# A change to a kernel

A Trainium2 kernel in raw Bass. Each change is traced through the code before it is run; then its result is given, and at the end why.

## The inputs

From the reference program:

~~~python
D_MODEL = 1024
BATCH = 1
SEQ = 512
DEPTH = 1
CHUNK = 64
LEFT_CHUNKS = 8
BAND = LEFT_CHUNKS + 1
EPS = 1e-5
D_FF = 2816
SSD_HEADS = 16
SSD_HEAD_DIM = 64
SSD_INNER = SSD_HEADS * SSD_HEAD_DIM
SSD_GROUPS = 2
SSD_STATE = 128
CONV_WIDTH = 4
CONV_DIM = SSD_INNER + 2 * SSD_GROUPS * SSD_STATE
ATT_HEADS = 8
ATT_HEAD_DIM = 64
ATT_INNER = ATT_HEADS * ATT_HEAD_DIM
MAX_REL = 256
MIX_WIDTH = SSD_INNER + ATT_INNER
PROJ_DIM = SSD_INNER + CONV_DIM + SSD_HEADS + 3 * ATT_INNER
DEPTH_2 = 2
PLE_DIM = 256
N_A_LAYERS = DEPTH_2 // 2
N_B_LAYERS = DEPTH_2 - N_A_LAYERS
GDN_HEADS = 8
GDN_HEAD_DIM = 128
GDN_WIDTH = GDN_HEADS * GDN_HEAD_DIM
GDN_CHUNK = 64
SB_HEADS = 8
SB_HEAD_DIM = 128
SB_WIDTH = SB_HEADS * SB_HEAD_DIM
SB_BLOCK = 128
FFN_HIDDEN = -(-8 * D_MODEL // (3 * 256)) * 256
EPS_2 = 1e-6
_drawn_inputs = setup_inputs
def setup_inputs(seed=0):
    out = dict(first_inputs(seed))
    for name, value in second_inputs(seed + 1).items():
        if name != "x":
            out[name + "_2"] = value
    return out
def setup_inputs(seed=0):
    import zlib
    import numpy as np
    out = dict(_drawn_inputs(seed))
    spreads = {}
    factors = {'ffn1_norm': 3.893,
     'ssd_norm': 3.308,
     'rel_bias': 8.0,
     'ffn2_norm': 6.852,
     'ln_mix_2': 3.123,
     'ln_ffn_2': 3.433,
     'ln_ple_2': 8.0,
     'gdn_norm_2': 5.903,
     'kv_norm_2': 5.655,
     'k_norm_2': 8.0,
     'sb_q_norm_2': 8.0}
    for name, (base, spread) in spreads.items():
        noise = np.random.default_rng([zlib.crc32(name.encode()), seed]).standard_normal(out[name].shape)
        drawn = base * np.exp(spread * noise) if base else spread * noise
        out[name] = __import__('jax').numpy.asarray(drawn.astype(out[name].dtype))
    for name, factor in factors.items():
        out[name] = (out[name] * factor).astype(out[name].dtype)
    return out
~~~

## The kernel

This version passes the check below. Parts that the changes do not touch are left out, as marked.

~~~python
from contextlib import ExitStack, contextmanager
import numpy as np
import concourse.bass as bass
from concourse import mybir
F32, F32R = mybir.dt.float32, mybir.dt.float32r
ALU, ACT, AX = mybir.AluOpType, mybir.ActivationFunctionType, mybir.AxisListType
P = 128
T = 512
NB = T // P
D = 1024
DK = D // P
D_FF = 2816
# ... lines 13 to 20 left out
W_SLOTS, RAW_SLOTS = 4, 2
# ... lines 22 to 25 left out
    plan, at = {}, 0
# ... lines 27 to 36 left out
MASKS = ["ident", "ones", "upper", "strict", "neg_tri", "neg_ones"] + [f"merge{b}" for b in LEVELS]
# ... lines 38 to 46 left out
        self.bank = 0
# ... lines 48 to 53 left out
        self.mids = 0
# ... lines 55 to 60 left out
        at = (self.unit, self.bank, self.group)
# ... lines 62 to 67 left out
        at = (self.unit, self.bank, self.group, self.prev_bank, self.squares)
# ... lines 69 to 74 left out
def each(eng, count, body, first=0, begin=0):
    at, end = begin + first, begin + count
# ... lines 77 to 96 left out
FILLS = ((("gate", 0), ("gate", 1), ("gate", 2)), (("gate", 3), ("gate", 4), ("out", 0, 0)),
         (("gate", 5), ("out", 1, 0), ("gate", 6)), (("gate", 7), ("out", 0, 1), ("out", 1, 1)))
AT_MIXER3 = AT_MIXER2 + 41 + FFN_UNITS + 10
SB_FILLS = ((("v", 0), ("v", 1)), (("v", 2), ("v", 3)), (("out", 0, 0), ("out", 1, 0)), (("out", 0, 1), ("out", 1, 1)))
# ... lines 101 to 117 left out
class Chain:
    def __init__(self, eng, sem):
        self.eng, self.sem, self.n, self.turn = eng, sem, 0, 0
    def step(self, ins):
        ins.then_inc(self.sem, 1)
        self.n += 1
    def wait(self):
        self.eng.wait_ge(self.sem, self.turn + self.n)
    def link(self, ins):
        self.step(ins)
        self.wait()
# ... lines 129 to 136 left out
def build(nc, units, x_t, p_t, vectors, constants, rel_table, out_t):
    base = (nc.sbuf_base + 31) // 32 * 32
    limit = nc.sbuf_usable_end
    KB = 1024
    def place(name, at, shape, dtype=F32):
        size = int(np.prod(shape[1:])) * 4
        assert base + at + size <= limit, (name, base + at + size, limit)
        return nc.alloc_sbuf_tensor_at(name, shape, dtype, offset=base + at)
    with ExitStack() as ctx:
        def sem(name):
            return ctx.enter_context(nc.semaphore(name))
# ... lines 148 to 153 left out
        mid_hi = place("mid_hi", 88 * KB, [P, 12, T], F32R)
        mid_lo = place("mid_lo", 112 * KB, [P, 12, T], F32R)
# ... lines 156 to 162 left out
        XG, MID_HI, MID_LO = 56 * KB, 88 * KB, 112 * KB
        M = 152 * KB
        mask = {name: const[:, i, :] for i, name in enumerate(MASKS)}
        ident, ones = mask["ident"], mask["ones"]
# ... lines 167 to 212 left out
        for n_, name in enumerate(("eg", "ao", "em", "at", "tt", "tm", "kb", "vb", "qkt", "kd")):
            gw[name] = [place(f"{name}{j}", MID_HI + (4 * n_ + 2 * j) * KB, [P, NB, P]) for j in range(2)]
        gw["dm"] = [place(f"dm{j}", MID_HI + (44 + 2 * j) * KB, [P, NB, P]) for j in range(2)]
        g_st = [place(f"g_st{j}", 138 * KB + j * 512, [P, P]) for j in range(2)]
        o_sq = [place(f"o_sq{j}", MID_HI + (40 + 2 * j) * KB, [P, T]) for j in range(2)]
        gate_at = (140 * KB, 142 * KB, M + 51 * KB + 256, M + 53 * KB + 256)
        gate2 = [place(f"gate2_{n_}", at, [P, T]) for n_, at in enumerate(gate_at)]
        k3 = place("k3", M, [P, 8, T])
        v3 = place("v3", M + 16 * KB, [P, NB, D])
# ... lines 222 to 227 stand in the diff
        ones_r = place("ones_r", M + 54 * KB, [P, P], F32R)
        n_rs3 = place("n_rs3", MID_LO + 16 * KB, [P, 4, T])
        ps = ctx.enter_context(nc.psum_tensor("ps", [P, 8, T], F32))
        s_const = sem("constants_loaded")
        s_const2 = sem("masks_loaded")
# ... lines 233 to 248 left out
        s_mhi = sem("mid_hi_ready")
        s_mlo = sem("mid_lo_ready")
# ... lines 251 to 273 left out
        def pe_column_layer(pe, w, count, after_first=None, x_hi=x_hi, x_lo=x_lo, sum_after=0):
            n0, b0, g = w.column_layer(count)
# ... lines 276 to 291 left out
        def pe_square_half(pe, w, tiles, rhs, ready):
            n0, b0, g, prev, _ = w.square_layer(tiles // 2)
# ... lines 294 to 312 left out
        def wait_square(eng, layer, units_, m):
            n0, _, _, _, squares = layer
# ... lines 315 to 318 left out
        def act_round(act, i, n):
# ... lines 320 to 322 left out
            nc.scalar.activation(w_hi[:, n % W_SLOTS, :], raw[:, n % RAW_SLOTS, :], ACT.Copy).then_inc(s_whi, 1)
        def act_ahead(act, n0, i, j):
            act_round(act, i, n0 + j + AHEAD)
        def act_prep(act, w, tiles, gain, ready, squares=True, x_hi=x_hi):
            c = COL[gain][0] if gain else None
            for m in tiles:
# ... lines 329 to 331 left out
                if gain:
                    nc.scalar.activation(x_hi[:, m, :], h[:, m, :], ACT.Copy, scale=vec[:, c + m:c + m + 1]).then_inc(s_xhi, 1)
# ... lines 334 to 339 left out
                if gain == "final_mix":
# ... lines 341 to 343 left out
                    nc.scalar.activation(sq2[:, m % 2, :], h[:, m, :], ACT.Square, scale=vec[:, f:f + 1]).then_inc(s_sq2, 1)
        def dve_prep(dve, w, tiles, gain, squares=True, x_hi=x_hi, x_lo=x_lo):
            for m in tiles:
                if gain:
                    c = COL[gain][0] + m
                    dve.wait_ge(s_xhi, w.tiles + 1)
                    nc.vector.scalar_tensor_tensor(out=x_lo[:, m, :], in0=h[:, m, :], scalar=vec[:, c:c + 1],
                                                   in1=x_hi[:, m, :].bitcast(F32), op0=ALU.mult, op1=ALU.subtract).then_inc(s_xlo, 1)
# ... lines 352 to 367 left out
        def act_rstd(act, w, bank, eps):
            act.wait_ge(s_msum, w.norms + 1)
            nc.scalar.activation(rstd[:, :], ps[:, bank, :], ACT.Ln, bias=eps, scale=1.0 / D).then_inc(s_lnv, 1)
            act.wait_ge(s_lnv, w.norms + 1)
            nc.scalar.activation(rstd[:, :], rstd[:, :], ACT.Exp, scale=-0.5).then_inc(s_rstd, 1)
            w.norms += 1
        def pe_ffn(pe, w, sum_after=0):
            for half, tiles in enumerate(HALVES):
# ... lines 376 to 382 left out
                for side in range(2):
                    pe_square_half(pe, w, tiles, lambda k: (mid_hi[:, k, :], mid_lo[:, k, :]),
                                   lambda k: pe.wait_ge(s_mlo, mids + k + 1))
                w.mids += tiles
        def act_ffn(act, w, eps, gain, load_p=None, early=0):
            for half, tiles in enumerate(HALVES):
# ... lines 389 to 397 left out
                def body(i, j):
                    if j >= ahead:
                        act_ahead(act, n0, i, j)
                    pair, done = j // 2 % 2, i * 2 + j // 2
                    if j % 2 == 0:
                        act.wait_ge(s_free, i * 4 + (b0 + j + 5))
                        nc.scalar.activation(ff_gate[:, pair, :], ff_gate[:, pair, :], ACT.Silu).then_inc(s_act1, 1)
                    else:
                        act.wait_ge(s_prod, gated + done + 1)
                        nc.scalar.activation(tile_at(mid_hi, done), ff_up[:, pair, :], ACT.Copy).then_inc(s_mhi, 1)
                each(act, 2 * tiles, body, first=max(1, ahead))
                if half == 1 and load_p is not None:
                    act.wait_ge(s_p, 16 * (w.plo // 2 + 1))
                    for k in range(2):
                        nc.scalar.activation(mid_hi[:, 10 + k, :], p_f[:, k, :], ACT.Copy).then_inc(s_phi, 1)
# ... lines 413 to 421 left out
        def dve_ffn(dve, w, scale, gain, split_p=False):
            for half, tiles in enumerate(HALVES):
# ... lines 424 to 428 left out
                def body(i, j):
                    u, pair, done = i * 4 + j, j // 2 % 2, i * 2 + j // 2
                    dve.wait_ge(s_used, n0 + u + 1)
                    if j % 2 == 0:
                        nc.vector.tensor_tensor(ff_gate[:, pair, :], ps[:, 4 * g + j % 4, :], rstd[:, :], ALU.mult).then_inc(s_free, 1)
# ... lines 434 to 450 left out
        def dve_add_to_h(dve, w, units_, side, scale, gain, prep=True):
# ... lines 452 to 509 left out
        OFF = {0: 4, 1: 8, 2: 7}
        def pairs():
            return [(0, 0), (0, 1), (0, 2), (0, 3), (1, 1), (1, 2), (1, 3), (3, 3), (2, 2), (2, 3)]
        PAIR = {p_: n_ for n_, p_ in enumerate(pairs())}
# ... lines 514 to 521 left out
        def pe_mixer1(pe, w):
# ... lines 523 to 541 left out
            def scores(x):
                rows, p = slice(64 * (x % 2), 64 * (x % 2) + 64), x // 2
                if x:
                    pe.wait_ge(s_sfree, x)
                for ib in range(NB):
                    last = nc.tensor.matmul(score_bank(ib), qk[rows, p, ib * P:(ib + 1) * P], qk[rows, 4 + p, 0:(ib + 1) * P], start=True, stop=True)
                last.then_inc(s_scores, 1)
# ... lines 549 to 558 left out
            def values(p):
                pe.wait_ge(s_pt, 6 * p + 6)
                if p == 0:
                    pe.wait_ge(s_free, b0 + 17)
                else:
                    pe.wait_ge(s_mlo, mids + p)
                for a in range(NB):
                    first = PAIR[a, a]
                    for j in range(2):
                        x = 2 * p + j
                        last = nc.tensor.matmul(ps[64 * j:64 * j + 64, OUT1, a * P:T], v_tok[:, a, 64 * x:64 * x + 64],
                                                at_pt[j][:, first:first + NB - a, :], start=(a == 0), stop=(a == NB - 1))
                last.then_inc(s_o, 1)
            def group_products(g_):
# ... lines 573 to 578 left out
                for m in range(NB):
                    b_block = bc[:, g_, m * P:(m + 1) * P]
                    last = nc.tensor.matmul(ps[:, 0, m * P:(m + 1) * P], b_block, bc[:, 2 + g_, m * P:(m + 1) * P], start=True, stop=True)
                    if m < NB - 1:
                        bk, at = divmod(OFF[m] * P, T)
# ... lines 584 to 640 left out
            def take(stream, count):
                for _ in range(count):
                    next(stream)
# ... lines 644 to 765 left out
        def act_mixer1(act, w, gain):
# ... lines 767 to 773 left out
            def exps(x):
                j = x % 2
                act.wait_ge(s_max, x + 1)
                for ib in range(NB):
                    last = nc.scalar.activation(score_row(j, ib), score_row(j, ib), ACT.Exp,
                                                bias=at_stat[:, j, 0, ib:ib + 1], accum_out=at_stat[:, j, 1, ib:ib + 1])
# ... lines 780 to 800 left out
            def conv_silu(c):
                act.wait_ge(s_conv, c + 1)
                _, dest = conv_tile1(c)
# ... lines 804 to 829 left out
            def decays(x):
# ... lines 831 to 834 left out
                for a in range(NB - 1):
                    for ib in range(a + 1, NB):
                        nc.scalar.activation(decay[:, slot, OFF[a] + ib - a - 1, :], ps[:, bank, ib * P:(ib + 1) * P], ACT.Exp,
                                             bias=bias_c[:, PAIR[a, ib], x:x + 1])
# ... lines 839 to 881 left out
        def dve_mixer1(dve, w, ch, gain):
# ... lines 883 to 896 left out
            def scale(x):
# ... lines 898 to 923 left out
            for m in range(NB):
                cols = slice(m * P, (m + 1) * P)
# ... lines 926 to 975 left out
            def weights(x):
                dve.wait_ge(s_dec, x + 1)
                nc.vector.tensor_tensor(decay[:, x % 4, :, :], decay[:, x % 4, :, :], cb[:, x // 8, :, :], ALU.mult).then_inc(s_m, 1)
# ... lines 979 to 1068 left out
        def pool_mixer1(pool, w, split_to):
            n0, _, _ = w.column_layer(9)
# ... lines 1071 to 1082 left out
        s_nq = sem("qk_normed")
# ... lines 1084 to 1139 left out
        def fill_tasks(p):
            tasks, end = [], 0
# ... lines 1142 to 1146 left out
        TASKS_BEFORE = [sum(len(fill_tasks(q)) for q in range(p)) for p in range(5)]
        PARTS_BEFORE = [3 * sum(item[0] == "out" for q in range(p) for item in FILLS[q]) for p in range(5)]
        def level(p, n, j):
            return (p * 6 + n) * 2 + j + 1
        def step(p, c, j):
            return p * 6 + 2 * c + j + 1
# ... lines 1153 to 1158 left out
        def level_out(j, part, b, c=None, side=None):
            at, n_ = part * 2 * P + (c * 64 if c is not None else 0), 64 if c is not None else 2 * P
            rows = slice(0, P) if side is None else slice(64 * side, 64 * side + 64)
            return ps[rows, LEVEL[j], at:at + n_].rearrange("p (g b) -> p g b", b=b)
        def pe_fill(pe, w, p):
            first = w.unit + 3 * p
            for t, (end, n, item, m) in enumerate(fill_tasks(p)):
                task, unit = TASKS_BEFORE[p] + t, first + n
# ... lines 1167 to 1211 left out
        def pe_mixer2(pe, w):
# ... lines 1213 to 1226 left out
            def products_of_k(p, j):
                x = 2 * p + j
                pe.wait_ge(s_gkb, x + 1)
                for c in range(NB):
                    cols = slice(c * P, (c + 1) * P)
                    last = nc.tensor.matmul(ps[:, SETUP[j], cols], qk2[:, 8 + x, cols], o_sq[j][:, cols], start=True, stop=True)
                last.then_inc(s_gkk, 1)
            def products_of_q(p, j):
                x = 2 * p + j
                pe.wait_ge(s_gin, x + 1)
                for c in range(NB):
                    cols = slice(c * P, (c + 1) * P)
# ... lines 1239 to 1286 left out
            def spare(stream, point):
                for _ in range(PIECES[point]):
                    next(stream)
            for p in range(4):
                stream = pe_fill(pe, w, p)
# ... lines 1292 to 1302 left out
                for n in range(6):
# ... lines 1304 to 1318 left out
                    for j in range(2):
                        x = 2 * p + j
                        if n == 1:
# ... lines 1322 to 1325 left out
                            for c in range(NB):
                                cols = slice(c * P, (c + 1) * P)
                                last = nc.tensor.transpose(ps[:, MOVED[j], cols], v2[:, x, cols], ident)
                            last.then_inc(s_gvt, 1)
                        if n == 2:
                            pe.wait_ge(s_gvb, x + 1)
                            for c in range(NB):
                                cols = slice(c * P, (c + 1) * P)
# ... lines 1334 to 1354 left out
                for j in range(2):
# ... lines 1356 to 1358 left out
                    for c in range(NB):
                        cols = slice(c * P, (c + 1) * P)
# ... lines 1361 to 1367 left out
                for c in range(NB):
                    cols = slice(c * P, (c + 1) * P)
# ... lines 1370 to 1409 left out
        def act_mixer2(act, w, gain):
# ... lines 1411 to 1433 left out
            def norms(b):
# ... lines 1435 to 1437 left out
                scale = (128.0, 128.0 * EPS_2) if b < 2 else (1.0, EPS_2)
# ... lines 1439 to 1479 left out
            first = w.unit
# ... lines 1481 to 1492 left out
            for p in range(4):
                for n in range(6):
# ... lines 1495 to 1513 left out
                    for j in range(2):
# ... lines 1515 to 1524 left out
                        if n == 2:
                            act.wait_ge(s_gcb, 1)
                            act.wait_ge(s_gkt, x + 1)
                            for c in range(NB):
                                cols = slice(c * P, (c + 1) * P)
# ... lines 1530 to 1573 left out
        def dve_mixer2(dve, w, ch, gain):
# ... lines 1575 to 1616 left out
                nc.vector.tensor_tensor(wide(gw["at"][j]), ps[:, SETUP[j], :], wide(gw["dm"][j]), ALU.mult).then_inc(s_gin, 1)
# ... lines 1618 to 1626 left out
            for u in range(N_QKV):
# ... lines 1628 to 1651 left out
                if u == 4:
# ... lines 1653 to 1655 left out
                    for m in range(NB):
                        cols = slice(m * P, (m + 1) * P)
# ... lines 1658 to 1677 left out
            dve.wait_ge(s_nq, 16)
            first, mids = w.unit, w.mids
            def take(p, taken, pieces):
                for t, (end, n, item, m) in enumerate(fill_tasks(p)):
                    if t < taken or end > pieces:
                        continue
                    task, unit = TASKS_BEFORE[p] + t, first + 3 * p + n
                    bank = SPARE[task % 2]
                    if item[0] == "gate":
                        x = item[1]
                        if x >= 4:
                            dve.wait_ge(s_on, x - 3)
                        dve.wait_ge(s_used, unit + 1)
                        nc.vector.tensor_tensor(gate2[x % 4][:, :], ps[:, bank, :], rstd[:, :], ALU.mult).then_inc(s_fill[task % 2], 1)
                        dve.wait_ge(s_fill[task % 2], task // 2 + 1)
                        dve.sem_inc(s_gev, 1)
                    else:
                        if m < 3:
                            parts = PARTS_BEFORE[p] + 3 * sum(other[0] == "out" for other in FILLS[p][:n])
                            dve.wait_ge(s_part, parts + m + 1)
                        else:
                            dve.wait_ge(s_used, unit + 1)
                        tile = 4 * item[1] + m
                        nc.vector.tensor_tensor(h[:, tile, :], ps[:, bank, :], h[:, tile, :], ALU.add).then_inc(s_fill[task % 2], 1)
                    taken = t + 1
                return taken
# ... lines 1704 to 1710 left out
            def out_lo(p, j):
                x = 2 * p + j
                dve.wait_ge(s_mhi, mids + x + 1)
                nc.vector.tensor_tensor(mid2_lo[:, x, :], v2[:, x, :], mid2_hi[:, x, :].bitcast(F32), ALU.subtract).then_inc(s_mlo, 1)
# ... lines 1715 to 1722 left out
            for p in range(4):
                taken = take(p, 0, pieces_to("b"))
                for n in range(6):
# ... lines 1726 to 1729 left out
                    for j in range(2):
# ... lines 1731 to 1734 left out
                        nc.vector.tensor_tensor(upper_half, upper_half, level_out(j, 1, b), ALU.subtract).then_inc(s_gd, 1)
# ... lines 1736 to 1751 left out
                    taken = take(p, taken, pieces_to(f"D{n}"))
# ... lines 1753 to 1758 left out
                for c in range(NB):
                    for j in range(2):
                        x = 2 * p + j
                        if c:
                            dve.wait_ge(s_guu, x + 1)
                            dve.wait_ge(s_gva, step(p, c - 1, j))
                            nc.vector.tensor_tensor(gw["vb"][j][:, c, :], gw["vb"][j][:, c, :], ps[:, LEVEL[j], 0:P], ALU.subtract).then_inc(s_gvn, 1)
                    for j in range(2):
                        x = 2 * p + j
                        if c < NB - 1:
                            dve.wait_ge(s_gop, step(p, c, j))
                            if c == 0:
                                nc.vector.tensor_copy(g_st[j][:, :], ps[:, LEVEL[j], P:2 * P]).then_inc(s_gs, 1)
                            else:
                                dve.wait_ge(s_gs, step(p, c - 1, j))
# ... lines 1774 to 1777 left out
                    taken = take(p, taken, pieces_to(f"s{c}" if c else "uw"))
# ... lines 1779 to 1798 left out
        def pool_mixer2(pool, w, split_to):
            w.column_layer(N_QKV)
            first = w.unit
            split_to(first + AHEAD)
            upper = mask["upper"].rearrange("p (a t) -> p a t", a=1).to_broadcast([P, NB, P])
            pool.wait_ge(s_nq, 16)
# ... lines 1805 to 1809 left out
            for p in range(4):
                for n in range(6):
# ... lines 1812 to 1824 left out
                    if n == 1:
                        split_to(first + AHEAD + 3 * p + 1)
                    if n == 5:
                        split_to(first + AHEAD + 3 * p + 2)
            split_to(first + AHEAD + 12)
# ... lines 1830 to 1833 left out
        def pe_embed(pe, w):
            for side in range(2):
                plo = w.plo
                pe_square_half(pe, w, 2, lambda k: (mid_hi[:, 10 + k, :], mid_lo[:, 10 + k, :]), lambda k: pe.wait_ge(s_plo, plo + k + 1))
# ... lines 1838 to 1841 left out
        def act_embed(act, w, gain):
            w.plo += 2
            for side in range(2):
                layer = w.square_layer(1)
                act_ahead(act, layer[0], 0, 0)
            n0, b0, g = w.column_layer(8)
            act_ahead(act, n0, 0, 0)
            act_rstd(act, w, 4 * (g ^ 1), EPS_2)
            for u in range(8):
                if u:
                    act_ahead(act, n0, 0, u)
                act.wait_ge(s_free, b0 + u + 5)
                nc.scalar.activation(ff_gate[:, u % 2, :], ff_gate[:, u % 2, :], ACT.Sigmoid).then_inc(s_gact, 1)
                if gain is not None:
                    if u:
                        act_prep(act, w, [u - 1], gain, lambda m: act.wait_ge(s_hup, w.hups + m + 1), x_hi=mid_hi)
            if gain is not None:
                act_prep(act, w, [7], gain, lambda m: act.wait_ge(s_hup, w.hups + m + 1), x_hi=mid_hi)
            w.hups += 8
        def dve_embed(dve, w, ch, gain):
# ... lines 1862 to 1870 left out
            for u in range(8):
# ... lines 1872 to 1874 left out
                ch.link(nc.vector.tensor_tensor(ff_gate[:, u % 2, :], ff_gate[:, u % 2, :], p_part[:, u, :], ALU.mult))
                nc.vector.tensor_tensor(h[:, u, :], h[:, u, :], ff_gate[:, u % 2, :], ALU.add).then_inc(s_hup, 1)
                if gain is not None and u:
                    dve_prep(dve, w, [u - 1], gain, x_hi=mid_hi, x_lo=mid_lo)
            if gain is not None:
                dve_prep(dve, w, [7], gain, x_hi=mid_hi, x_lo=mid_lo)
            w.hups += 8
# ... lines 1882 to 1887 stand in the diff
        s_swm = sem("sb_weights_masked")
        s_so = sem("sb_out")
        s_n32 = sem("qk_squares_in_full")
# ... lines 1891 to 1918 stand in the diff
            return t[:, j, :, :].rearrange("p a t -> p (a t)")
        def pe_mixer3(pe, w):
            n0, b0, g = w.column_layer(16)
            assert g == 0
            w.square_layer(4)
            def square_sum(c):
                pe.wait_ge(s_nsq, SUMS + c + 1)
# ... lines 1926 to 1933 left out
            for u in range(16):
                slot = (n0 + u) % W_SLOTS
                t_hi, t_lo = (mid_hi, mid_lo) if u < 8 else (x_hi, x_lo)
# ... lines 1937 to 1959 left out
            for kp in range(4):
# ... lines 1961 to 1963 left out
                for k2 in range(2):
                    k = 2 * kp + k2
                    hi, lo = w_hi[:, slot, k2 * T:(k2 + 1) * T], w_lo[:, slot, k2 * T:(k2 + 1) * T]
                    for m in range(NB):
                        if k == 0:
                            pe.wait_ge(s_free, b0 + 17 + m)
                        t_hi, t_lo = mid_hi[:, k, m * P:(m + 1) * P], mid_lo[:, k, m * P:(m + 1) * P]
                        out = ps[:, m, :]
                        nc.tensor.matmul(out, t_hi, hi, start=(k == 0), stop=False)
                        nc.tensor.matmul(out, t_lo, hi, start=False, stop=False)
                        last = nc.tensor.matmul(out, t_hi, lo, start=False, stop=(k == DK - 1))
                        if k == DK - 1 and m < 3:
                            last.then_inc(s_bank, 1)
                last.then_inc(s_used, 1)
# ... lines 1978 to 1985 stand in the diff
                    if item[0] == "v":
                        for k in range(DK):
                            unit = n0 + 20 + k // 2
                            slot, cols = unit % W_SLOTS, slice(k % 2 * T, (k % 2 + 1) * T)
                            pe.wait_ge(s_wlo, unit + 1)
                            t_hi, t_lo = mid_hi[:, k, m * P:(m + 1) * P], mid_lo[:, k, m * P:(m + 1) * P]
                            nc.tensor.matmul(out, t_hi, w_hi[:, slot, cols], start=(k == 0), stop=False)
                            nc.tensor.matmul(out, t_lo, w_hi[:, slot, cols], start=False, stop=False)
                            last = nc.tensor.matmul(out, t_hi, w_lo[:, slot, cols], start=False, stop=(k == DK - 1))
                            if m == 3 and k % 2 == 1:
                                last.then_inc(s_used, 1)
                            elif m < 3 and k == DK - 1:
                                last.then_inc(s_part, 1)
                            yield
                    else:
                        unit = n0 + 24 + 2 * item[2] + item[1]
                        slot = unit % W_SLOTS
                        pe.wait_ge(s_wlo, unit + 1)
                        for k2 in range(2):
                            x, at = 2 * item[2] + k2, k2 * T + m * P
                            pe.wait_ge(s_mlo, mids + x + 1)
                            hi, lo = w_hi[:, slot, at:at + P], w_lo[:, slot, at:at + P]
                            nc.tensor.matmul(out, hi, mid_hi[:, sb_tile(x), :], start=(k2 == 0), stop=False)
                            nc.tensor.matmul(out, hi, mid_lo[:, sb_tile(x), :], start=False, stop=False)
                            last = nc.tensor.matmul(out, lo, mid_hi[:, sb_tile(x), :], start=False, stop=(k2 == 1))
# ... lines 2011 to 2064 stand in the diff
            w.square_layer(2)
            def out_unit(unit, side, kp, final):
                slot = unit % W_SLOTS
                pe.wait_ge(s_wlo, unit + 1)
                for m, bank in enumerate(SIDES3[side]):
                    if not final and side == 0 and m >= 2:
                        pe.wait_ge(s_mlo, mids + 5 + m)
                    if not final and side == 1 and m >= 2:
                        pe.wait_ge(s_fill[m - 2], TASKS_BEFORE[4] // 2 + 10)
                    for k2 in range(2):
                        x, at = 2 * kp + k2, k2 * T + m * P
                        if m == 0:
                            pe.wait_ge(s_mlo, mids + x + 1)
                        hi, lo = w_hi[:, slot, at:at + P], w_lo[:, slot, at:at + P]
                        out = ps[:, bank, :]
                        nc.tensor.matmul(out, hi, mid_hi[:, sb_tile(x), :], start=(not final and k2 == 0), stop=False)
                        nc.tensor.matmul(out, hi, mid_lo[:, sb_tile(x), :], start=False, stop=False)
                        last = nc.tensor.matmul(out, lo, mid_hi[:, sb_tile(x), :], start=False, stop=(final and k2 == 1))
# ... lines 2083 to 2090 left out
        def act_mixer3(act, w, gain):
            n0, b0, g = w.column_layer(16)
            w.square_layer(4)
            act_ahead(act, n0, 0, 0)
            act_rstd(act, w, 4, EPS_2)
            def square(c):
                act.wait_ge(s_n32, c + 2)
                if c >= 4:
                    act.wait_ge(s_nsum, SUMS + c - 3)
                nc.scalar.activation(n_hi3[:, c % 4, :], n_sq3[:, c % 3, :], ACT.Copy).then_inc(s_nhi, 1)
            def norms(b):
                act.wait_ge(s_nsum, SUMS + 4 * b + 4)
                if b:
                    act.wait_ge(s_nq, SUMS + 4 * b)
                scale = (1.0 / P, EPS_2) if b < 2 else (1.0, P * EPS_2)
                nc.scalar.activation(n_rs3[:, :, :], ps[:, 4:8, :], ACT.Ln, bias=scale[1], scale=scale[0]).then_inc(s_nln, 1)
                act.wait_ge(s_nln, BATCHES + b + 1)
                nc.scalar.activation(n_rs3[:, :, :], n_rs3[:, :, :], ACT.Exp, scale=-0.5).then_inc(s_nrs, 1)
            for u in range(16):
                if u in (6, 10, 14):
                    norms(u // 4 - 1)
                if u:
                    act_ahead(act, n0, 0, u)
                    square(u - 1)
                if u < 4:
                    act_prep(act, w, range(2 * u, 2 * u + 2), "ln_mix1", lambda m: None, squares=False)
            for kp in range(4):
                act_ahead(act, n0, 0, 16 + kp)
                if kp == 0:
                    square(15)
# ... lines 2121 to 2152 stand in the diff
            layers = [w.square_layer(2), w.square_layer(2)]
            act_round(act, 0, n_t + 1 + AHEAD)
            w.mids += 8
            for side in range(2):
                act_round(act, 0, n_t + 2 + side + AHEAD)
                act_prep(act, w, range(4 * side, 4 * side + 4), gain, lambda m: act.wait_ge(s_free, layers[side][1] + m % 4 + 5))
        def dve_mixer3(dve, w, ch, gain):
# ... lines 2160 to 2162 left out
            def normed(b):
                dve.wait_ge(s_nrs, BATCHES + b + 1)
                src, name = (k3, "k_norm") if b < 2 else (q3, "sb_q_norm")
                for t in range(4):
                    m = 4 * (b % 2) + t
                    nc.vector.scalar_tensor_tensor(out=src[:, m, :], in0=src[:, m, :], scalar=vec[:, COL[name][0]:COL[name][0] + 1],
                                                   in1=n_rs3[:, t, :], op0=ALU.mult, op1=ALU.mult).then_inc(s_nq, 1)
            nc.vector.tensor_copy(ones_r[:, :], ones).then_inc(s_n32, 1)
            def square_lo(c):
                dve.wait_ge(s_nhi, c + 1)
                nc.vector.tensor_tensor(n_lo3[:, c % 3, :], n_sq3[:, c % 3, :], n_hi3[:, c % 4, :].bitcast(F32), ALU.subtract).then_inc(s_nsq, 1)
            for u in range(16):
                dest = k3[:, u, :] if u < 8 else q3[:, u - 8, :]
                dve.wait_ge(s_used, n0 + u + 1)
                nc.vector.tensor_tensor(dest, ps[:, u % 4, :], rstd[:, :], ALU.mult).then_inc(s_free, 1)
                if u >= 3:
                    dve.wait_ge(s_nsum, SUMS + u - 2)
# ... lines 2180 to 2187 left out
                    nc.vector.tensor_copy(rcol[:, :], ps[:, 7, 0:NB]).then_inc(s_rcol, 1)
                if u in (7, 11, 15):
                    normed(u // 4 - 1)
            square_lo(15)
            layer = w.square_layer(4)
            dve.wait_ge(s_rcol, 2)
# ... lines 2194 to 2204 stand in the diff
                        dve.wait_ge(s_part, part)
                    elif item[0] == "v":
                        dve.wait_ge(s_used, n0 + 24)
                    else:
                        dve.wait_ge(s_used, n0 + 25 + 2 * item[2] + item[1])
                    if item[0] == "v":
                        nc.vector.tensor_scalar(v3[:, m, T:2 * T], ps[:, SPARE[d], :], rcol[:, m:m + 1], None, ALU.mult).then_inc(s_fill[d], 1)
# ... lines 2212 to 2241 stand in the diff
            for side in range(2):
                layer = w.square_layer(2)
                for m in range(4):
                    if m < 3:
                        dve.wait_ge(s_bank, 3 * layer[4] + m + 1)
                    else:
# ... lines 2248 to 2255 left out
        def _(sp):
            def load(i, n, at=None):
                at = n if at is None else at
# ... lines 2259 to 2262 left out
            for part in range(4):
                rows = slice(2 * part * P, 2 * (part + 1) * P)
                sp.dma_start(h[:, 2 * part:2 * part + 2, :], x_t[rows, :].rearrange("(k p) t -> p k t", p=P)).then_inc(s_x[part], 16)
                if part == 1:
# ... lines 2267 to 2286 left out
            for part in range(4):
                sp.wait_ge(s_hup, 16 + 2 * (part + 1))
                rows = slice(2 * part * P, 2 * (part + 1) * P)
                sp.dma_start(out_t[rows, :].rearrange("(k p) t -> p k t", p=P), h[:, 2 * part:2 * part + 2, :]).then_inc(s_out, 16)
            sp.wait_ge(s_out, 64)
        @block.gpsimd
        def _(pool):
            w = Walk()
            pool_at = [0]
            def split_to(end):
                n0 = pool_at[0]
                def body(i, j):
                    n = n0 + j
                    pool.wait_ge(s_whi, i * 4 + (n + 1))
                    nc.gpsimd.tensor_tensor(w_lo[:, n % W_SLOTS, :], raw[:, n % RAW_SLOTS, :], w_hi[:, n % W_SLOTS, :].bitcast(F32), ALU.subtract).then_inc(s_wlo, 1)
# ... lines 2302 to 2315 left out
        def _(pe):
# ... lines 2317 to 2331 left out
        def _(act):
# ... lines 2333 to 2350 left out
        def _(dve):
# ... lines 2352 to 2372 left out
def kernel(**inputs):
# ... lines 2374 to 2385 left out
    def ffn_units(gate, up, down):
        parts, at = [], 0
        for tiles in HALVES:
            cols = slice(at * P, (at + tiles) * P)
# ... lines 2390 to 2415 left out
        at, n = COL[name]
# ... lines 2417 to 2444 left out
~~~

## The check

Each version is built for the chip and then run in the instruction-level simulator with its race detector on. The run must end, and the outputs must be finite and agree with the reference within bounds. A version can fail by a data race, a semaphore race, a deadlock, NaN or inf, wrong values, a read of memory that it has not written, or a refusal by the build. The simulator fills memory that was never written with NaN and refuses most reads of bytes that still belong to an earlier tile.

## Change 1, to the kernel above

~~~diff
--- before.py
+++ after.py
@@ -222,6 +222,9 @@
         q3 = place("q3", M + 32 * KB, [P, 8, T])
         sb_l = place("sb_l", XG, [P, 2, 10, P])
         sb_sp = place("sb_sp", XG + 10 * KB, [P, 2, 10, P])
+        sb_lo = place("sb_lo", XG + 10 * KB, [P, 2, 10, P], F32R)
+        sb_hi = place("sb_hi", XG + 20 * KB, [P, 2, 10, P], F32R)
+        tri_r = place("tri_r", XG + 30 * KB, [P, 2, P], F32R)
         n_hi3 = place("n_hi3", MID_HI + 16 * KB, [P, 4, T], F32R)
         n_sq3 = place("n_sq3", M + 48 * KB, [P, 3, T])
         n_lo3 = place("n_lo3", M + 48 * KB, [P, 3, T], F32R)
@@ -1882,6 +1885,10 @@
         s_sz = sem("sb_scores")
         s_ssp = sem("sb_softplus")
         s_sln = sem("sb_steps")
+        s_tri = sem("sb_masks_rounded")
+        s_soff = sem("sb_off_weights")
+        s_shi = sem("sb_softplus_hi")
+        s_slo = sem("sb_softplus_lo")
         s_slw = sem("sb_log_weights")
         s_sw = sem("sb_weights")
         s_swc = sem("sb_diagonal_clamped")
@@ -1891,28 +1898,24 @@
         s_nhi = sem("qk_squares_hi")
         SUMS, BATCHES = 16, 4
         SIDES3 = ((1, 2, 0, 3), (4, 5, 6, 7))
-        MAIN3, LATE3 = 12, 14
+        FIRST3 = (6, 5)
+        STEP3 = [(4, 2, 1)] * 6 + [(4, 3, 0), (4, 0, 0)]
+        assert sum(FIRST3) + sum(map(sum, STEP3)) == 64
         def sb_tile(x):
             return 8 + x if x < 4 else x - 4
-        def sb_fill(p):
-            first = TASKS_BEFORE[4] + (2 * p if p < 2 else 4 + 8 * (p - 2))
-            parts = PARTS_BEFORE[4] + (2 * p if p < 2 else 3 + 6 * (p - 2))
-            tasks = []
-            for item in SB_FILLS[p]:
-                if item[0] == "v":
-                    tasks.append((8 * len(tasks) + 8, item, item[1], first + len(tasks), parts + len(tasks) + 1))
-                else:
-                    for m in range(4):
-                        tasks.append((2 * len(tasks) + 2, item, m, first + len(tasks), parts + 3 * item[1] + m + 1))
+        def sb_tasks():
+            tasks, end, parts = [], 0, 0
+            for pair in SB_FILLS:
+                for item in pair:
+                    for m in (item[1],) if item[0] == "v" else range(4):
+                        end += 8 if item[0] == "v" else 2
+                        parts += m < 3
+                        tasks.append((end, item, m, TASKS_BEFORE[4] + len(tasks), PARTS_BEFORE[4] + parts))
             return tasks
-        def sb_pairs():
-            terms = [("neg_tri", 0, 0, NB), ("neg_tri", NB, NB, NB), ("neg_tri", 2 * NB, 2 * NB, 2)]
-            for a in range(NB):
-                for c in range(a + 1, NB):
-                    terms.append(("neg_ones", c, OFF[a] + c - a - 1, 1))
-                    if c < NB - 1:
-                        terms.append(("neg_ones", OFF[c], OFF[a] + c - a, NB - 1 - c))
-            return terms
+        def pieces3(x, part):
+            return sum(FIRST3) + sum(map(sum, STEP3[:x])) + sum(STEP3[x][:part + 1])
+        ROW3 = (0, 4, 8, 7)
+        SUFFIXES = ((0, 0, 0, 4), (0, 4, 4, 4), (0, 8, 8, 2), (1, 4, 1, 3), (1, 8, 2, 2), (1, 7, 3, 1), (1, 8, 5, 2), (1, 7, 6, 1), (1, 7, 9, 1))
         def sb_z(j):
             return ps[:, 3 * j:3 * j + 3, :].rearrange("p a t -> p (a t)")
         def sb_flat(t, j):
@@ -1978,8 +1981,8 @@
                 if kp < 2:
                     square_sum(14 + kp)
             mids = w.mids
-            def fill(p):
-                for end, item, m, task, part in sb_fill(p):
+            def fill():
+                for end, item, m, task, part in sb_tasks():
                     d = task % 2
                     out = ps[:, SPARE[d], :]
                     pe.wait_ge(s_fill[d], task // 2)
@@ -2011,54 +2014,53 @@
                             if k2 == 1:
                                 last.then_inc(s_used if m == 3 else s_part, 1)
                             yield
-            def scores(p, j):
-                x, b = 2 * p + j, 3 * j
-                pe.wait_ge(s_nq, SUMS + (12 if p < 2 else 16))
-                if p:
+            def scores(x):
+                b = 3 * (x % 2)
+                pe.wait_ge(s_nq, SUMS + (12 if x < 4 else 16))
+                if x >= 2:
                     pe.wait_ge(s_mlo, mids + x - 1)
-                for a in range(NB - 1):
-                    bk, at = divmod(b * T + OFF[a] * P, T)
-                    nc.tensor.matmul(ps[:, bk, at:at + (NB - 1 - a) * P], k3[:, x, a * P:(a + 1) * P], q3[:, x, (a + 1) * P:T],
-                                     start=(a != 2), stop=False, skip_group_check=True)
+                for a in (0, 1, 3, 2):
+                    bk, at = divmod(b * T + ROW3[a] * P, T)
+                    last = nc.tensor.matmul(ps[:, bk, at:at + (NB - a) * P], k3[:, x, a * P:(a + 1) * P], q3[:, x, a * P:T],
+                                            start=(a != 3), stop=False, skip_group_check=True)
+                last.then_inc(s_sz, 1)
+            def suffixes(x):
+                j = x % 2
+                for ready, part in ((s_shi, sb_hi), (s_slo, sb_lo)):
+                    pe.wait_ge(ready, x + 1)
+                    for kind, src, dst, n_ in SUFFIXES:
+                        bk, at = divmod(3 * j * T + dst * P, T)
+                        last = nc.tensor.matmul(ps[:, bk, at:at + n_ * P], tri_r[:, kind, :], part[:, j, src:src + n_, :],
+                                                start=False, stop=True, skip_group_check=True)
+                last.then_inc(s_slw, 1)
+            def values(x):
+                j, b = x % 2, 3 * (x % 2)
+                cols = slice(x * P, (x + 1) * P)
+                pe.wait_ge(s_soff, x + 1)
+                pe.wait_ge(s_swm, x + 1)
                 for a in range(NB):
-                    cols = slice(a * P, (a + 1) * P)
-                    last = nc.tensor.matmul(ps[:, b, cols], k3[:, x, cols], q3[:, x, cols], start=(a == 0), stop=False, skip_group_check=True)
-                last.then_inc(s_sz, 1)
-            def suffixes(p, j):
-                pe.wait_ge(s_ssp, 2 * p + j + 1)
-                for name, src, dst, n_ in sb_pairs():
-                    bk, at = divmod(3 * j * T + dst * P, T)
-                    last = nc.tensor.matmul(ps[:, bk, at:at + n_ * P], mask[name], sb_sp[:, j, src:src + n_, :],
-                                            start=False, stop=True, skip_group_check=True)
-                last.then_inc(s_slw, 1)
-            def values(p, j):
-                x, b = 2 * p + j, 3 * j
-                cols = slice(x * P, (x + 1) * P)
-                pe.wait_ge(s_swm, x + 1)
-                for a in range(NB - 1):
-                    nc.tensor.matmul(ps[:, b, a * P:(a + 1) * P], v3[:, a, cols], sb_l[:, j, a, :],
-                                     start=(a == 0), stop=False, skip_group_check=True)
-                    nc.tensor.matmul(ps[:, b, (a + 1) * P:T], v3[:, a, cols], sb_l[:, j, OFF[a]:OFF[a] + NB - 1 - a, :],
-                                     start=False, stop=False, skip_group_check=True)
-                nc.tensor.matmul(ps[:, b, (NB - 1) * P:T], v3[:, NB - 1, cols], sb_l[:, j, NB - 1, :],
-                                 start=False, stop=True, skip_group_check=True).then_inc(s_so, 1)
+                    last = nc.tensor.matmul(ps[:, b, a * P:T], v3[:, a, cols], sb_l[:, j, ROW3[a]:ROW3[a] + NB - a, :],
+                                            start=(a == 0), stop=(a == NB - 1), skip_group_check=True)
+                last.then_inc(s_so, 1)
+            pe.wait_ge(s_tri, 2)
             pe.wait_ge(s_free, b0 + 24)
             pe.wait_ge(s_nln, BATCHES + 4)
-            for p in range(4):
-                stream = fill(p)
-                for j in range(2):
-                    scores(p, j)
-                for _ in range(MAIN3):
+            stream = fill()
+            def spare(count):
+                for _ in range(count):
                     next(stream)
-                for j in range(2):
-                    suffixes(p, j)
-                for _ in range(LATE3 - MAIN3):
-                    next(stream)
-                values(p, 0)
-                for _ in range(16 - LATE3):
-                    next(stream)
-                values(p, 1)
-                assert next(stream, None) is None
+            for x in range(2):
+                scores(x)
+                spare(FIRST3[x])
+            for x in range(8):
+                suffixes(x)
+                spare(STEP3[x][0])
+                values(x)
+                spare(STEP3[x][1])
+                if x < 6:
+                    scores(x + 2)
+                spare(STEP3[x][2])
+            assert next(stream, None) is None
             w.unit += 8
             n_t = w.unit
             w.square_layer(2)
@@ -2121,32 +2123,48 @@
                 if kp == 2:
                     norms(3)
             ch = w.act_steps
-            for p in range(4):
-                if p == 0:
-                    act_ahead(act, n0, 0, 20)
-                for j in range(2):
-                    x, l_ = 2 * p + j, sb_flat(sb_l, j)
-                    act.wait_ge(s_sz, x + 1)
-                    if p:
-                        act.wait_ge(s_so, x - 1)
-                    ch.link(nc.scalar.activation(l_, sb_z(j)[:, 0:10 * P], ACT.Abs))
-                    ch.step(nc.scalar.activation(l_, l_, ACT.Exp, scale=-1.0))
+            def gap(x):
+                j = x % 2
+                l_ = sb_flat(sb_l, j)
+                act.wait_ge(s_sz, x + 1)
+                if x >= 2:
+                    act.wait_ge(s_so, x - 1)
+                ch.link(nc.scalar.activation(l_, sb_z(j)[:, 0:10 * P], ACT.Abs))
+                ch.step(nc.scalar.activation(l_, l_, ACT.Exp, scale=-1.0))
+            def log_part(x):
                 ch.wait()
-                for j in range(2):
-                    nc.scalar.activation(sb_flat(sb_l, j), sb_flat(sb_l, j), ACT.Ln, bias=1.0).then_inc(s_sln, 1)
-                for n in ((), (21, 22), (25,), (27,))[p]:
-                    act_ahead(act, n0, 0, n)
-                for j in range(2):
-                    x, l_ = 2 * p + j, sb_flat(sb_l, j)
-                    act.wait_ge(s_slw, x + 1)
-                    nc.scalar.activation(l_[:, 4 * P:10 * P], sb_z(j)[:, 4 * P:10 * P], ACT.Exp)
-                    act.wait_ge(s_swc, x + 1)
-                    nc.scalar.activation(l_[:, 0:4 * P], l_[:, 0:4 * P], ACT.Exp).then_inc(s_sw, 1)
-                for j in range(2):
-                    x = 2 * p + j
-                    act.wait_ge(s_so, x + 1)
-                    nc.scalar.activation(mid_hi[:, sb_tile(x), :], ps[:, 3 * j, :], ACT.Copy).then_inc(s_mhi, 1)
-                for n in ((), (23, 24), (26,), (28,))[p]:
+                nc.scalar.activation(sb_flat(sb_l, x % 2), sb_flat(sb_l, x % 2), ACT.Ln, bias=1.0).then_inc(s_sln, 1)
+            def softplus_hi(x):
+                act.wait_ge(s_ssp, x + 1)
+                nc.scalar.activation(sb_flat(sb_hi, x % 2), sb_flat(sb_sp, x % 2), ACT.Copy).then_inc(s_shi, 1)
+            def weights(x):
+                j = x % 2
+                l_ = sb_flat(sb_l, j)
+                act.wait_ge(s_slw, x + 1)
+                for a in range(NB - 1):
+                    off = slice((ROW3[a] + 1) * P, (ROW3[a] + NB - a) * P)
+                    last = nc.scalar.activation(l_[:, off], sb_z(j)[:, off], ACT.Exp)
+                last.then_inc(s_soff, 1)
+                act.wait_ge(s_swc, x + 1)
+                nc.scalar.activation(sb_l[:, j, 0:9:4, :], sb_l[:, j, 0:9:4, :], ACT.Exp)
+                nc.scalar.activation(sb_l[:, j, 7, :], sb_l[:, j, 7, :], ACT.Exp).then_inc(s_sw, 1)
+            act_ahead(act, n0, 0, 20)
+            gap(0)
+            log_part(0)
+            softplus_hi(0)
+            for x in range(8):
+                if x < 7:
+                    gap(x + 1)
+                weights(x)
+                if x == 2:
+                    act_ahead(act, n0, 0, 21)
+                if x < 7:
+                    log_part(x + 1)
+                act.wait_ge(s_so, x + 1)
+                nc.scalar.activation(mid_hi[:, sb_tile(x), :], ps[:, 3 * (x % 2), :], ACT.Copy).then_inc(s_mhi, 1)
+                if x < 7:
+                    softplus_hi(x + 1)
+                for n in {2: (22,), 3: (23, 24), 4: (25,), 5: (26,), 6: (27,), 7: (28,)}.get(x, ()):
                     act_ahead(act, n0, 0, n)
             w.unit += 8
             n_t = w.unit
@@ -2194,11 +2212,13 @@
             for m in range(NB):
                 wait_square(dve, (n0 + 16,) + layer[1:], 4, m)
                 nc.vector.tensor_scalar(v3[:, m, 0:T], ps[:, m, :], rcol[:, m:m + 1], None, ALU.mult).then_inc(s_free, 1)
-            strict = mask["strict"].rearrange("p (a t) -> p a t", a=1).to_broadcast([P, NB, P])
+            strict = mask["strict"].rearrange("p (a t) -> p a t", a=1).to_broadcast([P, 3, P])
+            nc.vector.tensor_copy(tri_r[:, 0, :], mask["neg_tri"]).then_inc(s_tri, 1)
+            nc.vector.tensor_copy(tri_r[:, 1, :], mask["neg_ones"]).then_inc(s_tri, 1)
             mids = w.mids
-            def take(p, begin, end):
-                for at, item, m, task, part in sb_fill(p):
-                    if at <= begin or at > end:
+            def take(taken, end):
+                for at, item, m, task, part in sb_tasks():
+                    if at <= taken or at > end:
                         continue
                     d = task % 2
                     if m < 3:
@@ -2212,30 +2232,41 @@
                     else:
                         tile = 4 * item[1] + m
                         nc.vector.tensor_tensor(h[:, tile, :], ps[:, SPARE[d], :], h[:, tile, :], ALU.add).then_inc(s_fill[d], 1)
-            def softplus(p, j):
-                dve.wait_ge(s_sln, 2 * p + j + 1)
+                return end
+            def softplus(x):
+                j = x % 2
+                dve.wait_ge(s_sln, x + 1)
                 ch.link(nc.vector.scalar_tensor_tensor(out=sb_flat(sb_sp, j), in0=sb_z(j)[:, 0:10 * P], scalar=0.0,
                                                        in1=sb_flat(sb_l, j), op0=ALU.max, op1=ALU.add))
-                nc.vector.tensor_tensor(sb_sp[:, j, 0:NB, :], sb_sp[:, j, 0:NB, :], strict, ALU.mult).then_inc(s_ssp, 1)
-            for p in range(4):
-                early = 0 if p < 2 else 8
-                take(p, 0, early)
-                softplus(p, 0)
-                take(p, early, MAIN3)
-                softplus(p, 1)
-                if p == 0:
+                nc.vector.tensor_tensor(sb_sp[:, j, 0:9:4, :], sb_sp[:, j, 0:9:4, :], strict, ALU.mult)
+                nc.vector.tensor_tensor(sb_sp[:, j, 7, :], sb_sp[:, j, 7, :], mask["strict"], ALU.mult).then_inc(s_ssp, 1)
+            def softplus_lo(x):
+                j = x % 2
+                dve.wait_ge(s_shi, x + 1)
+                nc.vector.tensor_tensor(sb_flat(sb_lo, j), sb_flat(sb_sp, j), sb_flat(sb_hi, j).bitcast(F32), ALU.subtract).then_inc(s_slo, 1)
+            softplus(0)
+            softplus_lo(0)
+            taken = take(0, sum(FIRST3))
+            for x in range(8):
+                j, begin = x % 2, pieces3(x, 0) - STEP3[x][0]
+                dve.wait_ge(s_slw, x + 1)
+                nc.vector.tensor_scalar(sb_l[:, j, 0:9:4, :], ps[:, 3 * j:3 * j + 3, 0:P], 0.0, None, ALU.min)
+                nc.vector.tensor_scalar(sb_l[:, j, 7, :], ps[:, 3 * j + 1, 3 * P:T], 0.0, None, ALU.min).then_inc(s_swc, 1)
+                taken = take(taken, begin + 2)
+                dve.wait_ge(s_sw, x + 1)
+                nc.vector.tensor_tensor(sb_l[:, j, 0:9:4, :], sb_l[:, j, 0:9:4, :], strict, ALU.mult)
+                nc.vector.tensor_tensor(sb_l[:, j, 7, :], sb_l[:, j, 7, :], mask["strict"], ALU.mult).then_inc(s_swm, 1)
+                taken = take(taken, pieces3(x, 0))
+                if x < 7:
+                    softplus(x + 1)
+                dve.wait_ge(s_mhi, mids + x + 1)
+                nc.vector.tensor_tensor(mid_lo[:, sb_tile(x), :], ps[:, 3 * j, :], mid_hi[:, sb_tile(x), :].bitcast(F32), ALU.subtract).then_inc(s_mlo, 1)
+                taken = take(taken, pieces3(x, 1))
+                if x < 7:
+                    softplus_lo(x + 1)
+                if x == 0:
                     normed(3)
-                for j in range(2):
-                    x = 2 * p + j
-                    dve.wait_ge(s_slw, x + 1)
-                    nc.vector.tensor_scalar(sb_flat(sb_l, j)[:, 0:4 * P], ps[:, 3 * j, :], 0.0, None, ALU.min).then_inc(s_swc, 1)
-                    dve.wait_ge(s_sw, x + 1)
-                    nc.vector.tensor_tensor(sb_l[:, j, 0:NB, :], sb_l[:, j, 0:NB, :], strict, ALU.mult).then_inc(s_swm, 1)
-                take(p, MAIN3, 16)
-                for j in range(2):
-                    x = 2 * p + j
-                    dve.wait_ge(s_mhi, mids + x + 1)
-                    nc.vector.tensor_tensor(mid_lo[:, sb_tile(x), :], ps[:, 3 * j, :], mid_hi[:, sb_tile(x), :].bitcast(F32), ALU.subtract).then_inc(s_mlo, 1)
+                taken = take(taken, pieces3(x, 2))
             w.unit += 8
             w.mids += 8
             n_t = w.unit
~~~

### Trace

1. Hunks in order.
- Placement adds `sb_lo` (XG+10 KB, the bytes of `sb_sp`), `sb_hi` (XG+20 KB) and `tri_r` (XG+30 KB).
- Four semaphores are added: `s_tri`, `s_soff`, `s_shi`, `s_slo`.
- Tables `FIRST3`, `STEP3`, `ROW3`, `SUFFIXES` and `sb_tasks` replace the per-pair ones.
- PE works per head x on banks 3j..3j+2. Suffix sums use F32R hi and lo parts.
- ACT is split into `gap`, `log_part`, `softplus_hi`, `weights`.
- DVE writes `tri_r`, runs per head, and moves `normed(3)` to the end of x == 0.

2. Space and aliases. `sb_l`, `sb_sp` and `sb_hi` take 2·10·128·4 = 10240 bytes each, and `tri_r` takes 1024. They end at XG+31 KB = 87 KB, below `MID_HI` at 88 KB. The placements of `x_hi` and `x_lo` are left out. If they lie here, their last reads are the u = 8..15 matmuls. DVE writes `tri_r` after `wait_square` for the v product that PE runs later, and matmuls complete in program order. These bytes are free by then.

3. Score layout. `ROW3` puts a=0 in blocks 0..3 (bank 0), a=1 in 4..6 (bank 1), a=3 in 7 (bank 1) and a=2 in 8..9 (bank 2). Order (0,1,3,2) with `start=(a != 3)` clears bank 1 once at a=1. Block 7 then meets clear bits and overwrites, as the Trainium skill's PSUM page describes. No output crosses a bank. The diagonals are 0, 4, 8, 7, matching `0:9:4` and 7, and also `ps[:, 3j:3j+3, 0:P]` and `3P:T`.

4. Are the suffix sums complete? Row 0 receives 4,5,6→1,2,3, then 8,9→2,3, then 7→3. Row 1 receives 8,9→5,6 and 7→6. Row 2 receives 7→9. The triangular part covers 0..3, 4..7 and 8..9. Nothing is missing or repeated. Both matmul operands are F32R, written by DVE and ACT under F32R names, and `pe.wait_ge(s_tri, 2)` covers the masks.

5. In-place split. `softplus_lo` writes `sb_lo` over `sb_sp` at identical addresses, after `s_shi` says that ACT has read it. DVE's first read of the products of the two masking instructions is also behind `s_ssp` and `s_shi`. Later, `softplus(x+1)` reuses the slot of x-1, whose suffix reads were awaited through `s_slw`. ACT rewrites `sb_hi` after `s_so`, which follows those suffixes on PE. All three reuses are ordered.

6. Fill counts. Start 11, then 7 per trip: 18, 25, 32, 39, 46, 53, 60, 64. The v tasks end at 8, 16, 24, 32, so v3's second half is evacuated before `values(4)`. At x=4, piece 43 starts a task and needs the one ending at 40. DVE takes up to 39+2 = 41 before waiting on `s_sw`. At x=6, piece 57 needs end 54, and DVE takes 55. At x=7, piece 63 needs end 60, already taken. The first out task with kp=1 starts at piece 49 (x=5) and needs heads 2 and 3, which are finished.

7. Can the engines wait in a ring? For x=0: ACT hi, DVE lo, PE suffixes, DVE clamp (`s_swc`), ACT exp (`s_sw`), DVE mask (`s_swm`), PE values (`s_so`), ACT `mid_hi`, DVE `mid_lo`. ACT runs `gap(1)` first, needing only `s_sz` ≥ 2, which `scores(1)` gives. `log_part(1)` precedes the wait for `s_so` and feeds `softplus(1)`. `scores(2)` needs `s_mlo` ≥ mids+1, given in DVE's trip 0. No ring shows. The body of `act_round` is left out.

8. Banks in `weights`. On `s_slw` ≥ x+1, ACT reads blocks 1..3, 5..6 and 9, in banks 3j, 3j+1 and 3j+2. On the same semaphore value DVE reads `ps[:, 3 * j:3 * j + 3, 0:P]` and block 7, in the same three banks. Does anything separate them? ACT waits for `s_swc` only after the off-diagonal exps, and DVE waits for nothing from those exps. The removed code gave ACT `4 * P:10 * P` (banks 1 and 2) and DVE bank 0, so its first accesses were disjoint. The Trainium skill's PSUM page states that a ScalarE read with a VectorE read on one bank and quadrant raises `PSUM_COLLISION`, even for disjoint columns. This stays open as an unordered pair of accesses. `gap(1)` may delay ACT at x=0, but that is timing only.

9. `normed(3)`. It reads `n_rs3[:, t, :]` for t = 0..3. `n_rs3` sits at `MID_LO + 16 * KB` = 128 KB. `mid_lo` starts at 112 KB with 2 KB tiles, so its tile 8 starts at 128 KB. `sb_tile(0)` is 8. In trip x = 0, DVE first runs `mid_lo[:, sb_tile(x), :]` with `.then_inc(s_mlo, 1)`, and only later, `if x == 0: normed(3)`. Thus `n_rs3[:, 0, :]` is overwritten before use. The removed code called `normed(3)` before any `mid_lo` write.

10. Is that write at least ordered before the read? After it come `take(…, 17)` with a wait on the task ending at 16, then `softplus_lo(1)` waiting on `s_shi` ≥ 2, then `normed` waiting on `s_nrs`. PE's pieces 16 and 17 are issued after `values(0)` and before `scores(2)`, the first PE wait on this `s_mlo`. ACT's `softplus_hi(1)` follows `mid_hi`, not `mid_lo`. `s_nrs` was reached earlier. So no wait depends on that increment. The Trainium skill's VectorE page says that the drain does not make a same-engine read-after-write safe, though an intervening operation removed the stale read in the measurement. As a semaphore relation, write and read are unordered.

11. The value consequence: `q3[:, 4, :]` is multiplied by the low residue of head 0's output in place of its reciprocal norm. Head 4's scores would be finite and badly wrong if that read were let through. PE reads them in `scores(4)` after `s_nq` reaches SUMS+16.

12. Weighing. Two faults are shown. The same-bank ACT and DVE reads are unordered in every trip, from x = 0. The displaced `normed(3)` reads overwritten bytes on every schedule, and its write/read pair also has no semaphore ordering. With the race detector on, the forecast is that a race report, from the bank pair or the 128 KB bytes, comes ahead of the comparison. A refused read of the bytes that `mid_lo` wrote is the alternative if both pairs count as ordered.

Verdict before the run: it fails with a data race (chance of passing: 4 in 100).

### Result

The version failed with a data race.

~~~text
PsumBankConflict: PSUM bank conflict (core 0): Activation READ(ps) and the earlier DVE READ(ps) both use PSUM bank 0, partitions 0-31, and nothing orders them: the earlier instruction is DVE instruction #1283 and engine Activation is only synchronized with DVE instructions through #1281.
Prior Instruction I-16682 : DVE TensorScalarPtr wait:S[sb_log_weights]>=1 out=[dt.float32@sb_l_142_set:[[2560, 128], [512, 3], [1, 128]]] in=[dt.float32@ps_set:[[4096, 128], [512, 3], [1, 128]], 0] op0=AluOpType.min reverse0=False op1=AluOpType.bypass reverse1=False apply_transpose=False is_tensor_scalar_addr=False is_scalar_tensor_tensor=False is_tensor_tensor_scan=False negate_second_output=False 
Current Instruction I-13558 : ACT Activation wait:S[sb_log_weights]>=1 out=[dt.float32@sb_l_142_set+128:[[2560, 128], [1, 384]]] in=[dt.float32@ps_set+128:[[4096, 128], [1, 384]], 0, 1, 0] func=ActivationFunctionType.Exp 
~~~

## Trying a fix

Step 8 found this fault. The message's Activation READ is the x = 0 off-diagonal exp and its DVE READ is the first of the two clamps, the one without `s_swc`, both released by `sb_log_weights` at 1 in bank 0. A repair must order them, or keep them in different banks, for every head. Steps 9 and 10 give the second fault, `normed(3)`, mended too.

~~~diff
--- before.py
+++ after.py
@@ -2142,9 +2142,9 @@
                 l_ = sb_flat(sb_l, j)
                 act.wait_ge(s_slw, x + 1)
+                act.wait_ge(s_swc, x + 1)
                 for a in range(NB - 1):
                     off = slice((ROW3[a] + 1) * P, (ROW3[a] + NB - a) * P)
                     last = nc.scalar.activation(l_[:, off], sb_z(j)[:, off], ACT.Exp)
                 last.then_inc(s_soff, 1)
-                act.wait_ge(s_swc, x + 1)
                 nc.scalar.activation(sb_l[:, j, 0:9:4, :], sb_l[:, j, 0:9:4, :], ACT.Exp)
                 nc.scalar.activation(sb_l[:, j, 7, :], sb_l[:, j, 7, :], ACT.Exp).then_inc(s_sw, 1)
@@ -2248,4 +2248,5 @@
             softplus_lo(0)
             taken = take(0, sum(FIRST3))
+            normed(3)
             for x in range(8):
                 j, begin = x % 2, pieces3(x, 0) - STEP3[x][0]
@@ -2265,6 +2266,4 @@
                 if x < 7:
                     softplus_lo(x + 1)
-                if x == 0:
-                    normed(3)
                 taken = take(taken, pieces3(x, 2))
             w.unit += 8
~~~

ACT now reads the score banks only after both DVE clamps, which need nothing from those exps, so no ring is added. `normed(3)` runs before the x = 0 clamp, and the `s_swc` and `s_sw` exchange separates its reads of `n_rs3` from the later `mid_lo` write. Semaphore counts and space are unchanged. The main risk is a fault that the early stop hid, in the mixed F32R accumulation or the weight rounds, whose bodies are partly left out. Chance of passing: 85 in 100.

The patched version passed the check.

The run confirms that the version passes with both mends; neither was tested alone, and nothing was run on a chip. The patch cures both faults. It gives up the overlap of the off-diagonal exps with the clamps. The forecast's "ACT now reads the score banks only after both DVE clamps" holds for `weights(x)` alone: the `ACT.Abs` read in `gap(x)` comes before them, and `s_sln` orders it before DVE's reads.

## Why change 1 failed

The deciding rule is in the message and on the Trainium skill's PSUM page: two engines on one bank and quadrant need an order, read against read and at disjoint columns included. The removed code protected the start by layout, DVE in bank 3j and ACT in the other two. In the patched version the second clamp carries `s_swc`, so both precede every exp in `weights(x)`. A run on a chip could go wrong: overlapping reads raise the error and mostly return wrong data. Whether they overlap in time was not run.

The trace in hindsight. The forecast before the run was right, and step 8 decided it. It had the three banks, the removed layout and the shared wait.

Steps 9 to 11 named the second fault, `normed(3)` after head 0's `mid_lo` write. The arithmetic holds, 112 + 8·2 = 128 KB, but no run tested it alone. The patched version does not have it, since `normed(3)` comes before the first trip. Whether the detector would report that same-engine pair was not run. Step 2 rested on the unseen placement of `x_hi` and `x_lo`, and step 7 on the unseen body of `act_round`; the pass of the patched version shows no fault at either.

To carry over. When a change re-lays blocks across PSUM banks, list for each semaphore value every engine it releases and the banks and quadrants each touches before a later wait orders the engines; disjoint columns in one bank and quadrant do not separate ScalarE from VectorE, even for reads.
